# A change to a kernel

A Trainium2 kernel in raw Bass. Each change is traced through the code before it is run; then its result is given, and at the end why.

## The inputs

From the reference program:

~~~python
D_MODEL = 1024
BATCH = 1
SEQ = 512
DEPTH = 1
MIX_WIDTH = D_MODEL
POOL_WIDTH = D_MODEL // 4
POOL_WINDOWS = (2, 4, 8, 16)
POOL_GROUP = POOL_WIDTH // len(POOL_WINDOWS)
HEAD_DIM = 64
ATTN_WIDTH = MIX_WIDTH - POOL_WIDTH
N_HEADS = ATTN_WIDTH // HEAD_DIM
DILATED_CONFIGS = ((128, 1), (512, 4), (2048, 16))
BLOCK = 128
ROPE_THETA = 10000.0
IN_WIDTH = POOL_WIDTH + 3 * ATTN_WIDTH
_FF_RAW = -(-8 * D_MODEL // 3)
D_FF = ((_FF_RAW + 255) // 256) * 256
EPS = 1e-6
CHUNK = 64
Q_BLOCK = 128
H_DIFF = 4
H_FOX = 6
H_CHUNK = 6
N_PREV_CHUNKS = 8
REL_CLIP = 128
D_FF_2 = 2816
CONV_WIDTH = 3
PLE_DIM = 256
NEG_INF = -1e30
W_DIFF = H_DIFF * HEAD_DIM
W_FOX = H_FOX * HEAD_DIM
W_CHUNK = H_CHUNK * HEAD_DIM
MIX_WIDTH_2 = W_DIFF + W_FOX + W_CHUNK
IN_SIZES = (W_DIFF,) * 5 + (W_FOX,) * 3 + (H_FOX,) + (W_CHUNK,) * 3
IN_COLS = sum(IN_SIZES)
IN_SPLITS = tuple(int(c) for c in np.cumsum(IN_SIZES)[:-1])
_drawn_inputs = setup_inputs
def setup_inputs(seed=0):
    out = dict(first_inputs(seed))
    for name, value in second_inputs(seed + 1).items():
        if name != "x":
            out[name + "_2"] = value
    return out
def setup_inputs(seed=0):
    import zlib
    import numpy as np
    out = dict(_drawn_inputs(seed))
    spreads = {}
    factors = {'qk_gain_2': 3.888,
     'lam_params_2': 8.0,
     'subln_gain_2': 5.3,
     'rel_bias_2': 8.0,
     'conv_b_2': 6.306,
     'ln_ple_2': 38.568,
     'ln_ffn_2': 3.699}
    for name, (base, spread) in spreads.items():
        noise = np.random.default_rng([zlib.crc32(name.encode()), seed]).standard_normal(out[name].shape)
        drawn = base * np.exp(spread * noise) if base else spread * noise
        out[name] = __import__('jax').numpy.asarray(drawn.astype(out[name].dtype))
    for name, factor in factors.items():
        out[name] = (out[name] * factor).astype(out[name].dtype)
    return out
~~~

## The kernel

This version passes the check below. Parts that the changes do not touch are left out, as marked.

~~~python
from contextlib import ExitStack
import numpy as np
import concourse.bass as bass
from concourse import mybir
P = 128
S = 512
T = S // P
D = 1024
KB = D // P
FF = 2816
MT = FF // P
HD = 64
# ... lines 13 to 37 left out
POOL_PARTS = 4
# ... lines 39 to 56 left out
def norm_steps(b):
    if b == 0:
        return [("pre", 0), ("pre", 1), ("hook", 0), ("turned", 0), ("pre", 2), ("turned", 1), ("pre", 3), ("turned", 2),
                ("turned", 3)]
    first = [("post", 0), ("post", 1), ("pre", 0), ("pre", 1), ("hook", 0)]
    if b == 4:
        return first + [("post", 2), ("turned", 0), ("post", 3), ("pre", 2), ("turned", 1), ("pre", 3), ("turned", 2),
                        ("hook", 1), ("turned", 3)]
    return first + [("turned", 0), ("turned", 1), ("post", 2), ("post", 3), ("hook", 1), ("pre", 2), ("pre", 3),
                    ("turned", 2), ("turned", 3)]
# ... lines 67 to 90 left out
SHIFTS = [{"act": {"S": 0.6, "T": -0.12, "out_rows": -1.8, "split": -0.42, "values": -0.12},
           "all": {"N": -0.12, "PV": 1.24, "T": -0.12, "mean": 1.5},
           "dve": {"out_rows": -0.88, "split_rest": -0.3},
           "pool": {"N": 0.6, "mean": -2.42, "pool_d": -0.9, "split_lo": -1.2}},
          {"act": {"S": 0.12, "exp": 0.72, "od_square": 0.9, "out_rows": 0.3},
           "all": {"PV": -1.0, "values": 0.18},
           "dve": {"N": -0.78, "turn": 0.42},
           "pool": {"N": -0.6, "zeros": -5.6}}]
class Slots:
    RANK = {kind: i for i, kind in enumerate((
        "split", "exp", "proj", "poolproj", "values", "square", "early rows", "zeros", "N", "N2", "mix",
        "split_lo", "out", "mixT", "T", "T2", "early sum", "S", "E", "PV", "PVd", "decay", "poolmix",
        "od_square", "combine", "table", "mask", "widen", "mean", "pool_d", "decay_ln", "decay_log", "decay_abs", "lam_sum",
        "lam_exp", "lam", "sum", "rows", "turn", "split_rest", "out_rows"))}
# ... lines 105 to 109 left out
    def add(self, n, *steps):
        self.at.setdefault(n, []).extend(steps)
    def in_order(self):
        self.pos = {}
        for n in sorted(self.at):
            for i, s in enumerate(self.at[n]):
                self.pos[s] = n + 0.02 * self.rank(s) + 1e-5 * i
        return sorted(self.pos, key=self.pos.get)
def mixer_plan(chunks, units, diff_maps, tables, outs, late):
    b = int(diff_maps > 0)
    slots, first = Slots({k for k, chunk in enumerate(chunks) if chunk[0] == "d"}), {}
    n = loads = 0
    def low_parts(load, n, shared):
        for i, later in enumerate((0, 0) if shared else ((0, 1, 2, 2), (0, 0, 0, 1))[b]):
            slots.add(n + later, ("split_lo", load, i))
        if shared:
            slots.add(n + 1, ("split_rest", load, 1))
    for k, chunk in enumerate(chunks):
        first[k] = n
        if k == 0 and diff_maps:
            for i, tile in enumerate(FIRST_TILES):
# ... lines 131 to 138 left out
        for half in range(1 if chunk[0] == "pool" else 2):
            loads += 1
            for i in range(2):
                slots.add(n + i + 0, ("split", loads, i))
            low_parts(loads, n, diff_maps and loads >= 12)
            for t in range(2 * POOL_PARTS if chunk[0] == "pool" else T):
                slots.add(n, ("poolproj", k, t // POOL_PARTS, t % POOL_PARTS) if chunk[0] == "pool" else ("proj", k, half, t))
                n += 1
    end = n
    slots.add(6, ("zeros",))
    ready = {}
    if not diff_maps:
        slots.add(first[2], ("lam_sum",))
        slots.add(first[2] + 2, ("lam_exp",))
        slots.add(first[2] + 4, ("lam",))
    for k, chunk in enumerate(chunks):
        kind = chunk[0]
        if kind == "pool":
            n = first[k] + POOL_PARTS
            for m in range(2):
                for step in [("widen", m, j) for j in range(2 + 2 * m)] + [("mean", m, 0), ("mean", m, 1), ("pool_d", m)]:
                    slots.add(n, step)
                    n += 1
                slots.add(n + 2, ("poolmix", m))
            continue
        normed = kind in ("d", "fox", "chk")
        for t in range(T):
            n = first[k] + T + t
            if kind in ("qkv", "fox", "chk"):
                slots.add(n + 0, ("values", k, t))
            if normed:
                slots.add(n, ("square", k, t))
                slots.add(n + 0, ("sum", k, t))
            slots.add(n + {"d": 2, "fox": 1, "chk": 1}.get(kind, 0), ("rows", k, t))
        if chunk == ("fox", 0):
            slots.add(n + 2, ("decay_abs",))
            slots.add(n + 3, ("decay_ln",), ("decay_log",))
            slots.add(n + 5, ("decay",))
        if kind in ATTENDED:
            queries = n + {"d": 3, "fox": 2, "chk": 2}.get(kind, (2, 1)[b])
            keys = queries + (kind == "d")
            slots.add(queries, ("turn", k, 0))
            slots.add(keys, ("turn", k, 1))
            ready[maps_of(chunk)[0] // 2] = keys + (4 if chunk == ("fox", 0) else 2)
    at = -1
    for n, (m, t) in enumerate(units):
        at = max(at + 1, ready[m // 2])
        slots.add(at, ("S", m, t))
        for step in tables.get(n, ()):
            slots.add(at + 1, step)
        if m >= diff_maps:
            slots.add(at + 1, ("N", m, t))
            slots.add(at + 4, ("T", m, t))
            slots.add(at + 4, ("E", m, t))
            if t == 0:
                slots.add(at + 0 + (6 if diff_maps or m == units[-1][0] else 7 if m == units[-1][0] - 4 else 5), ("PV", m))
        else:
            slots.add(at + 1, ("exp", m, t))
        if m < diff_maps and m % 2:
            slots.add(at + 1, ("N2", m // 2, t))
            slots.add(at + 2, ("mix", m // 2, t))
            slots.add(at + (4, 5)[b], ("T2", m // 2, t))
            if t == 0 and m % 4 == 3:
                n = max(at + 5, end + 1) + m // 4
                slots.add(n, ("PVd", m // 4), ("od_square", m // 4), ("combine", m // 4))
                slots.add(n + (5, 2)[m // 4], ("mixT", m // 4))
    for j in range(2):
        for k in range(RB):
            slots.add(first[8 + j] + 4 + 2 * k if diff_maps else end - 4 + 2 * j + k, ("out_rows", j, k))
        slots.add(end, ("split", loads + 1, j))
        if diff_maps:
            slots.add(end, ("split_lo", loads + 1, j))
        else:
            slots.add(end + 1 + j, ("split_rest", loads + 1, j))
    if diff_maps:
        slots.add(end, ("split_rest", loads + 1, 1))
    for i, n in enumerate(outs):
        slots.add(end + n, ("out", i // 2, i % 2))
    steps = slots.in_order()
    pos = slots.pos
    for i, (step, mark) in enumerate(late):
        pos[step] = pos[mark] - 1e-3 + 1e-6 * i if mark in pos else 1e6 + i
# ... lines 221 to 229 stand in the diff
    units = sum([units_of(c) for c in chunks if c[0] in ATTENDED], [])
    late = [(("out", 0, 2), ("poolmix", 1)), (("out", 0, 3), None), (("out", 1, 2), None), (("out", 1, 3), None)]
    return chunks, units, mixer_plan(chunks, units, 0, {}, (0, 2, 4, 6), late)
def block2_plan():
    chunks = [("fox", i) for i in range(3)] + [("chk", i) for i in range(3)] + [("d", h) for h in range(4)] + [("dv",)]
    units = sum([units_of(c) for c in chunks if c[0] in ATTENDED], [])
    tables = {}
    for i in range(2, 10):
        n = units.index((12 + i if i < 8 else 2 * (i - 8) + 1, 0))
        tables.setdefault(n, []).append(("table", i))
        if i < 6:
            tables.setdefault(n + 2, []).append(("mask", i))
    late = [(("out", 0, 2), ("mixT", 1)), (("out", 1, 2), ("mixT", 1)), (("out", 0, 3), None), (("out", 1, 3), None)]
    return chunks, units, mixer_plan(chunks, units, 8, tables, (1, 3, 4, 6), late)
class Counts:
    def __init__(self, steps, base):
        self.of, self.n = {}, dict(base)
        for s in steps:
            self.of[s] = dict(self.n)
            kind = s[0]
            if kind in ("proj", "out") or kind == "poolproj" and s[3] == POOL_PARTS - 1:
                self.n["product"] += 1
            if kind == "rows" or kind == "poolproj" and s[3] == POOL_PARTS - 1:
                self.n["bank"] += 1
            if kind in ("turn", "PV", "PVd", "mixT", "decay", "poolmix"):
                self.n["shared"] += 1
            if kind in ("turn", "S", "sum", "E", "N", "N2", "mix", "PV", "out_rows"):
                self.n[kind] += 1
            if kind in ("T", "T2"):
                self.n["turned"] += 1
# ... lines 260 to 267 stand in the diff
    N_OUT, N_DOWN, N_UP = D // (RB * P), MT // RB, 2 * (MT // 2)
    N_ROWS = N_OUT - 2
    C_OUT1 = 2 * PAIRS + 1
    C_UP1 = C_OUT1 + N_OUT
    C_DOWN1 = C_UP1 + 4
    C_MIX2 = C_DOWN1 + N_DOWN
    C_OUT2 = C_MIX2 + 2 * len(chunks2)
    C_UP2 = C_OUT2 + N_OUT
    C_DOWN2 = C_UP2 + 2 * WHOLE
    C_PP = C_DOWN2 + N_DOWN
    C_GATE = C_PP + 1
    C_END = C_GATE + GATE_LOADS
    G_OUT1 = n1.n["product"] - 2 * T
    G_UP1 = G_OUT1 + T * N_OUT
    G_DOWN1 = G_UP1 + 8
    G_MIX2 = G_DOWN1 + T * N_DOWN
    n2 = Counts(steps2, {**n1.n, "product": G_MIX2})
    G_OUT2 = n2.n["product"] - 2 * T
    G_UP2 = G_OUT2 + T * N_OUT
    G_DOWN2 = G_UP2 + 4 * WHOLE
    G_PP = G_DOWN2 + T * N_DOWN
    G_GATE = G_PP + T
    class Mixer:
        pass
    mixers = []
    for b, (cnt, steps, chunks, units, c0, norm) in enumerate(((n1, steps1, chunks1, units1, 0, 0),
                                                               (n2, steps2, chunks2, units2, C_MIX2, 2))):
        m = Mixer()
        m.b, m.cnt, m.steps, m.chunks, m.c0, m.norm = b, cnt, steps, chunks, c0, norm
        m.c_out = (C_OUT1, C_OUT2)[b]
        m.orders = (orders1, orders2)[b]
        m.g_out = cnt.n["product"] - 2 * T
        m.unit = {s[1:]: cnt.of[s]["S"] for s in steps if s[0] == "S"}
        m.chunk_of_map = {map_: k for k, c in enumerate(chunks) if c[0] in ATTENDED for map_ in maps_of(c)}
        m.loads, m.load_at, m.consumed, m.bank_free, m.work_free, m.ring_at = [], {}, [], {}, {}, {}
        bank_free, work_free = {}, 0
        for k, chunk in enumerate(chunks):
            for half in range(1 if chunk[0] == "pool" else 2):
                m.load_at[k, half] = len(m.loads)
                m.loads.append((k, KH * half, KB if chunk[0] == "pool" else KH))
                last = ("poolproj", k, 1, POOL_PARTS - 1) if chunk[0] == "pool" else ("proj", k, half, T - 1)
                m.consumed.append(cnt.of[last]["product"] + 1)
            for t in range(2 if chunk[0] == "pool" else T):
                m.bank_free[k, t] = bank_free.get(t)
                bank_free[t] = cnt.of[("poolproj", k, t, POOL_PARTS - 1) if chunk[0] == "pool" else ("rows", k, t)]["bank"] + 1
            m.work_free[k] = work_free
            if chunk[0] in ATTENDED:
                work_free = cnt.of["turn", k, 1]["shared"] + 1
                m.ring_at[k] = len(m.ring_at)
        m.bank_end = bank_free
        m.values_hi = {}
        for s in steps:
            if s[0] == "values":
                m.values_hi[s[1:]] = len(m.values_hi) + 1 + 24 * b
        m.buffer_free, turned = {}, {}
        for s in steps:
            if s[0] == "T":
                turned[m.unit[s[1:]]] = cnt.of[s]["turned"] + 1
            if s[0] == "T2":
                turned[m.unit[2 * s[1] + 1, s[2]]] = cnt.of[s]["turned"] + 1
        for key, u in m.unit.items():
            m.buffer_free[key] = turned.get(u - NPROB)
        m.mixed_free = {m.unit[2 * s[1], s[2]] + NPROB: cnt.of[s]["mix"] + 1 for s in steps if s[0] == "mix"}
        m.pt_set, m.pt_free, users = {}, {}, []
        for map_, t in units:
            diff = b == 1 and map_ < 8
            if t == T - 1 and not diff:
                m.pt_set[map_] = len(users) % 2
# ... lines 336 to 352 stand in the diff
    for m in mixers:
        for n, (k, kb0, kbs) in enumerate(m.loads):
            dmas[m.c0 + n] = len(columns(m.chunks[k]))
    def raw_count(c):
        return 16 * sum(dmas[c % 2:c + 1:2])
    def more_dmas(b, slot):
        first = (C_UP1, C_UP2)[b]
        c = first + (slot - first) % 2
        return raw_count(c) - (8 * c + 16 - 8 * (c % 2))
    def turn_of(mx, k, key):
        base = 6 * (mx.ring_at[k] % 2) + key
        return P * key, (base, base + 3), {"qkv": 0, "d": 0, "fox": 2, "chk": 4}[mx.chunks[k][0]] + key
    def tile_of_map(mx, m):
        return 6 * (mx.ring_at[mx.chunk_of_map[m]] % 2) + 3 * (m % 2)
    def ring_free(mx, k):
        earlier = [j for j, at_ in mx.ring_at.items() if at_ == mx.ring_at[k] - 2]
        return mx.unit[maps_of(mx.chunks[earlier[0]])[1], 0] + 1 if earlier else 0
    def value_pair(mx, k):
        return {"qkv": 0, "fox": 0, "chk": 3}[mx.chunks[k][0]] + mx.chunks[k][1]
    def pair_map(mx, pair):
        return 8 * mx.b + 2 * pair
    def table_of_map(m):
        return 6 + m // 2 if m < 8 else None if m < 14 else m - 14
    def mix_place(mx, m):
        return 2 + (m - 8 * mx.b) // 2, HD * (m % 2)
    def sum_column(h, t):
        return 2 * T * (h // 2) + 2 * t + h % 2
    def td_blocks(t):
        first = (9, 7, 4, 0)[t]
        return slice(first, first + t + 1)
    with ExitStack() as ctx:
        def sb(name, shape, dt=F32):
            return ctx.enter_context(nc.sbuf_tensor(name, shape, dt))
        def sem(name):
            return ctx.enter_context(nc.semaphore(name))
        x = sb("x", [P, T, D])
        h_hi = sb("h_hi", [P, KB, S], F32R)
        h_lo = sb("h_lo", [P, KB, S], F32R)
        w_raw = sb("w_raw", [P, 2, CHUNK])
        w_hi = sb("w_hi", [P, 2, CHUNK], F32R)
        w_lo = sb("w_lo", [P, 2, CHUNK], F32R)
        ident = sb("ident", [P, P])
        nid = sb("nid", [P, 6], F32R)
        y_ss = sb("y_ss", [P, 2 * T])
        y_rs = sb("y_rs", [P, 2 * T])
        x_ss = sb("x_ss", [P, 5 * T])
        x_rs = sb("x_rs", [P, 5 * T])
        den = sb("den", [P, 8])
        neg_max = sb("neg_max", [P, 8])
        rden = sb("rden", [P, 8])
        qk_ss = sb("qk_ss", [P, 4, 4])
        qk_rs = sb("qk_rs", [P, 4, 4])
        half_neg = sb("half_neg", [P, 2 * T])
        gcol = sb("gcol", [P, 8])
        lam = sb("lam", [P, 8])
        den_c = sb("den_c", [P, 2 * T])
        rs_c = sb("rs_c", [P, 2 * T])
        den_d = sb("den_d", [P, 4 * T])
        gate_bias = sb("gate_bias", [P, 6])
        pool_inv = sb("pool_inv", [P, 2, 16])
        pool_gain = sb("pool_gain", [P, 2])
        decay = sb("decay", [P, 2, T, 6])
        arena_kib = 108
        sb("spare", [P, 97])
        sb("arena", [P, int(arena_kib * KIB) // 4])
        arena_start = nc.sbuf_base - int(arena_kib * KIB)
        ps = ctx.enter_context(nc.psum_tensor("ps", [P, 8, 512], F32))
        def at(name, kib, shape, dt=F32):
            assert kib * KIB + int(np.prod(shape[1:])) * 4 <= arena_kib * KIB, name
            return nc.alloc_sbuf_tensor_at(name, shape, dt, offset=arena_start + int(kib * KIB))
        hid = at("hid", 0, [P, MT, S])
        st_hi = at("st_hi", 44, [P, 2, RB, S], F32R)
        st_lo = at("st_lo", 52, [P, 2, RB, S], F32R)
        y_scaled = at("y_scaled", 60, [P, 2, D])
        h_tok = at("h_tok", 68, [P, 2, D])
        junk = at("junk", 76, [P, D])
        act_gate = at("act_gate", 80, [P, 2, S])
        act_val = at("act_val", 84, [P, 2, S])
        p_tok = at("p_tok", 88, [P, T, 256])
        pT = at("pT", 92, [P, RB, S])
# ... lines 433 to 440 left out
        w_sum = [at(f"w_sum{i}", kib, [P, KH, P]) for i, kib in enumerate((56, 58, 104, 106))]
        p1, p35, p5 = (at(name, kib, [P, 2, HALF]) for name, kib in (("p1", 88), ("p35", 90), ("p5", 92)))
        t_sums = [at(f"t_sum{i}", 20 + 4 * i, [P, KH, HALF]) for i in range(4)]
        t_hi = [at(f"t_hi{i}", kib, [P, KH, HALF], F32R) for i, kib in enumerate((60, 68, 76))]
        t_lo = [at(f"t_lo{i}", kib, [P, KH, HALF], F32R) for i, kib in enumerate((64, 72, 84))]
        t3_lo = at("t3_lo", 88, [P, KH, HALF], F32R)
        t4_hi = at("t4_hi", 98.5, [P, KH, HALF], F32R)
        t4_lo = [at(f"t4_lo{i}", kib, [P, KH // 2, HALF], F32R) for i, kib in enumerate((96, 106))]
# ... lines 449 to 451 left out
        mixT = at("mixT", 0, [P, KB, S])
        work = at("work", 16, [P, T, CW])
        vs = at("vs", 20, [P, 3, T, 2, P], F32R)
        out_hi = [[at(f"out_hi{b}{j}", kib, [P, RB, S], F32R) for j, kib in enumerate(((24, 58), (24, 20))[b])] for b in range(2)]
        out_lo = [[at(f"out_lo{b}{j}", kib, [P, RB, S], F32R) for j, kib in enumerate(((66, 62), (28, 36))[b])] for b in range(2)]
# ... lines 457 to 459 left out
        pt_hi = at("pt_hi", 82, [P, 2, 13, P], F32R)
        pt_lo = at("pt_lo", 95, [P, 2, 13, P], F32R)
# ... lines 462 to 515 left out
        biased = sem("biased")
# ... lines 517 to 591 left out
        def gate_pieces(j, t):
            return [(i, at_, wide, G_GATE + T * j + t + (1 if at_ == 0 else 2))
                    for i, (c, t2, at_, wide) in enumerate(GATE_PIECES) if j == 2 * c + 1 and t == t2]
# ... lines 595 to 685 left out
        def _(sp):
# ... lines 687 to 707 left out
            def out_chunks(w, c0, b):
                for j, c in enumerate(OUT_ORDER[b]):
                    load(c0 + j, (c0 + j) % 2, rows(w)[c], rows=True)
            def mixed_pairs(w, c0):
# ... lines 712 to 721 left out
                with sp.Fori(1, N_MIXED) as q:
                    for half, (sem_, value) in enumerate(((gate_w_sums, 4 * q), (gate_w_lo, gate_pieces_done(q - 1, 2)))):
# ... lines 724 to 728 left out
            def blocks(gate, up):
                for i in range(2):
                    for e, w in enumerate((gate, up)):
                        load(C_UP1 + 2 * i + e, (C_UP1 + e) % 2, cols(w, CW * i))
                for e, w in enumerate((gate, up)):
                    sp.wait_ge(lo_done, 4 * (C_UP1 + e + 3))
                    sp.dma_start(by_cols((C_UP1 + e) % 2)[0], cols(w, 2 * CW)).then_inc(raw_block[e], 16)
                with sp.Fori(1, N_BLOCK // 2) as i:
                    for e, w in enumerate((gate, up)):
# ... lines 738 to 789 left out
            for i, (c, t, at_, wide) in enumerate(GATE_PIECES):
# ... lines 791 to 795 left out
        def _(pool):
# ... lines 797 to 833 left out
            def mixer(mx):
                own_n, own_d = mx.cnt.of[mx.steps[0]]["N"], 0
                for s in mx.orders["pool"]:
# ... lines 837 to 844 left out
                    elif kind == "combine":
# ... lines 846 to 854 left out
                    elif kind == "N2":
                        h, t = s[1:]
                        u, col = mx.unit[2 * h, t], sum_column(h, t)
# ... lines 858 to 861 left out
                    elif kind == "N":
                        u, kn = mx.unit[s[1:]], P * (s[2] + 1)
# ... lines 864 to 867 left out
                    elif kind == "table":
                        i = s[1]
                        last = max(mx.unit[m, 0] for m in range(20) if table_of_map(m) == i - 2)
                        pool.wait_ge(biased, last + 1)
# ... lines 872 to 956 left out
            pool.wait_ge(shared_filled, n1.n["shared"])
# ... lines 958 to 981 left out
            pool.wait_ge(shared_filled, n2.n["shared"])
# ... lines 983 to 996 left out
        def _(act):
# ... lines 998 to 1021 left out
            def norm(b, post, g_y, hooks):
                for kind, t in norm_steps(b):
# ... lines 1024 to 1036 left out
                    elif kind == "turned":
# ... lines 1038 to 1041 left out
            def values_hi(mx, k, t):
                act.wait_ge(products_done, mx.cnt.of["proj", k, 1, t]["product"] + 1)
                if value_pair(mx, k) >= 3:
                    earlier = pair_map(mx, value_pair(mx, k) - 3) + 1
                    act.wait_ge(shared_filled, mx.cnt.of["PV", earlier]["shared"] + 1)
                act.activation(values(mx, k, t)[0], value_columns(t), ACT.Copy).then_inc(v_hi_done, 1)
            def mixer(mx):
                of_block[0] = mx.b
                for s in mx.orders["act"]:
# ... lines 1051 to 1061 left out
                    elif kind == "turn":
# ... lines 1063 to 1066 left out
                        act.wait_ge(shared_filled, of["shared"] + 1)
# ... lines 1068 to 1071 left out
                        if j == 0:
                            act.wait_ge(turn_hi_done, 2 * (of["turn"] + 1))
# ... lines 1074 to 1077 left out
                    elif kind == "exp" or kind == "S" and not (mx.b and s[1] < 8):
                        u, kn = mx.unit[s[1:]], P * (s[2] + 1)
# ... lines 1080 to 1084 left out
                        act.wait_ge(biased, u + 1)
                        act.activation(p, p, ACT.Exp, bias=neg_max[:, u % 8:u % 8 + 1], scale=-1.0,
                                       accum_out=total).then_inc(exp_done, 1)
                    elif kind == "T":
                        m, t = s[1], s[2]
                        act.wait_ge(prob_turned, of["turned"] + 1)
                        if t == T - 1 and mx.pt_free[m]:
                            act.wait_ge(shared_filled, mx.pt_free[m])
                        act.activation(pt_hi[:, mx.pt_set[m], t:4 * t + 1:3, :],
                                       ps[:, mx.bank[s], 0:P * (t + 1)].rearrange("p (j n) -> p j n", n=P), ACT.Copy)\
                            .then_inc(pt_hi_done, 1)
                    elif kind == "T2":
                        h, t = s[1], s[2]
                        act.wait_ge(prob_turned, of["turned"] + 1)
# ... lines 1099 to 1103 left out
                    elif kind == "PV":
                        act.wait_ge(shared_filled, of["shared"] + 1)
                        act.activation(tmp[0:HD, :], ps[HD:P, mx.bank[s], :], ACT.Copy).then_inc(pv_low_done, 1)
                    elif kind == "out_rows":
                        j, k, c = s[1], s[2], OUT_ORDER[mx.b][s[1]]
                        if k == 0:
                            act.wait_ge(scores_done, mx.unit[(9, 13)[mx.b], 0] + 1)
                            act.wait_ge(shared_filled, mx.cnt.of["PV", pair_map(mx, (3, 5)[mx.b]) + 1]["shared"] + 1)
                            act.wait_ge(shared_read, mx.cnt.of["PV", pair_map(mx, 2 * c - 1) + 1]["shared"] + 1)
                        act.activation(out_hi[mx.b][j][:, k, :], mixT[:, RB * c + k, :], ACT.Copy).then_inc(out_hi_done, 1)
                    elif kind == "od_square":
                        act.wait_ge(shared_filled, mx.cnt.of["PVd", s[1]]["shared"] + 1)
                        act.activation(tmp[:, :], ps[:, mx.bank["PVd", s[1]], :], ACT.Square, scale=0.125)\
# ... lines 1117 to 1120 left out
                    elif kind == "decay_abs":
                        act.wait_ge(decay_in, 1)
                        act.activation(decay[:, 1, :, :], decay[:, 1, :, :], ACT.Exp).then_inc(decay_exp, 1)
                    elif kind == "decay_ln":
                        act.wait_ge(decay_sum, 1)
                        act.activation(decay[:, 1, :, :], decay[:, 1, :, :], ACT.Ln).then_inc(decay_ln, 1)
                    elif kind == "decay":
                        act.wait_ge(ft_zeroed, 1)
                        act.wait_ge(shared_filled, of["shared"] + 1)
# ... lines 1130 to 1166 left out
            def block_swiglu():
# ... lines 1168 to 1220 left out
                def period(p, e, last=False):
# ... lines 1222 to 1226 left out
                    if last:
# ... lines 1228 to 1233 left out
                    if last:
# ... lines 1235 to 1245 left out
                    if last:
# ... lines 1247 to 1254 left out
                    if last:
# ... lines 1256 to 1262 left out
                    if not last:
# ... lines 1264 to 1269 left out
                period(N_BLOCK - 2, 0, last=True)
                act.wait_ge(part_done, parts_done(N_BLOCK - 1, 3))
            def conv_swiglu(c0, g0, hid0):
# ... lines 1273 to 1322 left out
                def mixed_pair(q, e, first=False, last=False):
                    i = q + WHOLE
                    if last:
# ... lines 1326 to 1356 left out
                    if last:
# ... lines 1358 to 1367 left out
                    if not last:
# ... lines 1369 to 1394 left out
                mixed_pair(q, 1, last=True)
# ... lines 1396 to 1407 left out
            row_products((mixT, 0), N_OUT, C_OUT1, G_OUT1,
                         [(shared_read, n1.of["poolmix", 1]["shared"] + 1)], start=2, used=mixers[0].first_rows,
                         last_ready=[(shared_read, n1.n["shared"])])
# ... lines 1411 to 1415 left out
            row_products((mixT, 1), N_OUT, C_OUT2, G_OUT2,
                         [(shared_read, n2.of["PV", 19]["shared"] + 1)], start=2, used=mixers[1].first_rows,
                         last_ready=[(shared_read, n2.n["shared"])])
# ... lines 1419 to 1440 left out
        def _(dve):
# ... lines 1442 to 1450 left out
            def norm(b, post, g_y, hooks, between=None):
                for kind, t in norm_steps(b):
# ... lines 1453 to 1482 left out
                    elif kind == "turned":
# ... lines 1484 to 1508 left out
            def rows_of_projection(mx, s):
# ... lines 1510 to 1533 left out
                else:
                    r = mx.cnt.of["sum", k, t]["sum"]
                    if mx.chunks[k] == ("fox", 0):
                        dve.tensor_tensor(decay[:, 0, t, :], bank[:, 384:390], gate_bias[:, :], ALU.add)
# ... lines 1538 to 1546 left out
            def lower_parts(mx, s, of):
                key, bank = s[2], mx.bank[s]
                col, tiles, g = turn_of(mx, s[1], key)
                dve.wait_ge(zeros_set, mx.b + 1)
                for i, tile in enumerate(tiles):
                    rows, others = head_rows(i)
                    dve.wait_ge(turn_hi_done, 2 * of["turn"] + i + 1)
                    low = ring[others, tile, :] if key else ring[rows, tile + 2, :]
# ... lines 1555 to 1558 left out
            z_gate, e_gate = decay[:, 0, :, :], decay[:, 1, :, :]
            def decay_abs(mx):
                gates = max(mx.cnt.of[s]["bank"] for s in mx.steps if s[0] == "rows" and mx.chunks[s[1]] == ("fox", 0))
# ... lines 1562 to 1564 left out
            def combine(mx, pair):
                bank = ps[:, mx.bank["PVd", pair], :].rearrange("p (n d) -> p n d", d=HD)
# ... lines 1567 to 1575 left out
            def biased_scores(mx, m, t):
                u, kn = mx.unit[m, t], P * (t + 1)
# ... lines 1578 to 1591 left out
                if mx.buffer_free.get((m, t)):
                    dve.wait_ge(prob_turned, mx.buffer_free[m, t])
                dve.tensor_tensor_reduce(out=prob[:, u % NPROB, 0:kn], in0=ps[:, mx.bank["S", m, t], 0:kn], in1=table, scale=-1.0,
                                         scalar=BIG, op0=ALU.add, op1=ALU.min, accum_out=neg_max[:, u % 8:u % 8 + 1])\
                    .then_inc(biased, 1)
            def mixer(mx):
                for s in mx.orders["dve"]:
# ... lines 1599 to 1606 left out
                    elif kind == "poolmix":
                        dve.wait_ge(shared_filled, of["shared"] + 1)
                        dve.tensor_scalar(mixT[:, s[1], :], ps[:, mx.bank[s], :], pool_gain[:, s[1]:s[1] + 1], None, ALU.mult)\
                            .then_inc(shared_read, 1)
                    elif kind == "mixT":
                        dve.wait_ge(shared_filled, of["shared"] + 1)
                        dve.tensor_scalar(mixT[:, s[1], :], ps[:, mx.bank[s], :], gcol[:, 6:7], None, ALU.mult)\
                            .then_inc(shared_read, 1)
                    elif kind == "turn":
                        lower_parts(mx, s, of)
                    elif kind == "out_rows":
                        j, k, c = s[1], s[2], OUT_ORDER[mx.b][s[1]]
                        dve.wait_ge(out_hi_done, 4 * mx.b + 2 * j + k + 1)
                        dve.tensor_tensor(out_lo[mx.b][j][:, k, :], mixT[:, RB * c + k, :],
# ... lines 1621 to 1647 left out
                    elif kind == "decay":
# ... lines 1649 to 1651 left out
                    elif kind == "combine":
                        combine(mx, s[1])
                    elif kind == "S":
                        biased_scores(mx, s[1], s[2])
                    elif kind == "N":
                        u = mx.unit[s[1:]]
                        dve.wait_ge(exp_done, u + 1)
                        dve.reciprocal(rden[:, u % 8:u % 8 + 1], den[:, u % 8:u % 8 + 1]).then_inc(rden_done, 1)
                    elif kind == "N2":
                        u = mx.unit[2 * s[1], s[2]]
                        dve.wait_ge(exp_done, u + 2)
                        dve.reciprocal(rden[:, u % 8:u % 8 + 1], den[:, u % 8 + 1:u % 8 + 2]).then_inc(second_rden, 1)
                    elif kind == "mix":
                        u, kn = mx.unit[2 * s[1], s[2]], P * (s[2] + 1)
# ... lines 1666 to 1669 left out
                    elif kind == "E":
                        m, t = s[1:]
                        bank, blocks = mx.bank["T", m, t], slice(t, 4 * t + 1, 3)
                        dve.wait_ge(pt_hi_done, mx.cnt.of["T", m, t]["turned"] + 1)
                        dve.tensor_tensor(pt_lo[:, mx.pt_set[m], blocks, :],
                                          ps[:, bank, 0:P * (t + 1)].rearrange("p (j n) -> p j n", n=P),
                                          pt_hi[:, mx.pt_set[m], blocks, :].bitcast(F32), ALU.subtract)\
                            .then_inc(pt_lo_done, 1)
                    elif kind == "PV":
                        kb, low = mix_place(mx, s[1])
                        dve.wait_ge(pv_low_done, of["PV"] + 1)
                        dve.tensor_tensor(mixT[low:low + HD, kb, :], ps[0:HD, mx.bank[s], :], tmp[0:HD, :], ALU.add)\
# ... lines 1682 to 1705 left out
            def block_swiglu(st0):
# ... lines 1707 to 1733 left out
                def begin():
# ... lines 1735 to 1747 left out
                    for n, name in enumerate(("S1", "A11", "A12", "S4")):
                        lo(name, 0, n + 1)
                    for n, name in enumerate(("A22", "S2")):
# ... lines 1751 to 1766 left out
                def period(p, e, last=False, first=False):
# ... lines 1768 to 1773 left out
                    if last:
# ... lines 1775 to 1781 left out
                    if last:
# ... lines 1783 to 1787 left out
                    lo("S3", 1 - e, round_done(p + 2, 2 if last else 4))
# ... lines 1789 to 1796 left out
                    if last:
# ... lines 1798 to 1804 left out
                    if not last:
# ... lines 1806 to 1829 left out
                period(N_BLOCK - 2, 0, last=True)
# ... lines 1831 to 1840 left out
            def conv_swiglu(c0, g0, st0):
# ... lines 1842 to 1869 left out
                def turned_lo(n):
                    dve.wait_ge(t_hi_done2, n)
                    if n == 4:
                        for i, low in enumerate(t4_lo):
# ... lines 1874 to 1893 left out
                def whole_pair(i):
# ... lines 1895 to 1909 left out
                    else:
                        for n, name in enumerate(("A11", "S1", "A12", "S4")):
# ... lines 1912 to 1925 left out
                def mixed_pair(q, e, first=False, last=False):
                    i = q + WHOLE
                    if last:
# ... lines 1929 to 1948 left out
                    if last:
                        for quarter in range(4):
                            split_lo(C_DOWN2, C_DOWN2 % 2, quarter)
                    else:
                        for n, name in enumerate(("A11", "S1", "A12")):
# ... lines 1954 to 1964 left out
                mixed_pair(N_MIXED - 1, 1, last=True)
# ... lines 1966 to 1974 left out
            dve.wait_ge(shared_read, n1.n["shared"])
            dve.wait_ge(lo_done, 4 * (C_OUT1 + 2))
            row_products((mixT, 0), N_OUT, C_OUT1, G_OUT1, 0, start=2)
# ... lines 1978 to 1983 left out
            dve.wait_ge(shared_read, n2.n["shared"])
            dve.wait_ge(lo_done, 4 * (C_OUT2 + 2))
            row_products((mixT, 1), N_OUT, C_OUT2, G_OUT2, N_ROWS + N_DOWN, start=2)
# ... lines 1987 to 2007 left out
        def _(pe):
            def products(out_, pairs, first=True, last=True):
                for n, (s_hi, s_lo, m_hi, m_lo) in enumerate(pairs):
                    pe.matmul(out_, s_hi, m_hi, start=first and n == 0, stop=False, skip_group_check=True)
                    pe.matmul(out_, s_hi, m_lo, start=False, stop=False, skip_group_check=True)
                    mm = pe.matmul(out_, s_lo, m_hi, start=False, stop=last and n == len(pairs) - 1,
                                   skip_group_check=True)
                return mm
            def turn(b, t):
# ... lines 2017 to 2021 left out
            def turn_ahead(b, t):
                for t2 in ((), (2,), (3,), ())[t]:
                    turn(b, t2)
# ... lines 2025 to 2036 left out
            def by_semaphore(name):
                return {"biased": biased, "pt_lo": pt_lo_done, "pt_hi": pt_hi_done, "shared": shared_read}[name]
# ... lines 2039 to 2057 left out
            def mixer(mx):
                for s in mx.orders["pe"]:
                    kind, of = s[0], mx.cnt.of[s]
                    if kind == "proj":
                        k, half, t = s[1:]
                        n = mx.load_at[k, half]
                        if (k, half, t, mx.b) == (0, 0, 0, 0):
                            turn(0, 0)
                            turn(0, 1)
                        if k == 0 and mx.b == 1 and (half, t) in ((1, 1), (0, 2)):
                            turn(mx.norm, 3 - half)
# ... lines 2069 to 2090 left out
                    elif kind == "poolproj":
# ... lines 2092 to 2099 left out
                        mm = products(ps[:, m, :], [(hi[:, i, col], lo[:, i, col], h_hi[:, i, :], h_lo[:, i, :])
                                                    for i in range(per * part, per * part + per)],
                                      first=part == 0, last=part == POOL_PARTS - 1)
                        if part == POOL_PARTS - 1:
                            mm.then_inc(products_done, 1)
                    elif kind == "out":
# ... lines 2106 to 2108 left out
                        def ready(k, half):
# ... lines 2110 to 2113 left out
                            elif j == 0 and k == 0:
                                name, count = mx.bank_last[2 * t + half]
# ... lines 2116 to 2118 left out
                    elif kind == "turn":
# ... lines 2120 to 2126 left out
                    elif kind == "mixT":
                        pe.wait_ge(shared_read, mx.cnt.of["PVd", s[1]]["shared"] + 1)
# ... lines 2129 to 2132 left out
                    elif kind == "poolmix":
# ... lines 2134 to 2137 left out
                    elif kind == "decay":
# ... lines 2139 to 2141 left out
                        for t in range(T):
                            for j in range(t + 1):
                                mm = pe.matmul(ps[0:6, bank, P * t:P * t + P], decay[:, 0, j, :],
# ... lines 2145 to 2147 left out
                    elif kind == "S":
# ... lines 2149 to 2151 left out
                        if t == T - 1:
                            pe.wait_ge(shared_read, mx.cnt.of["turn", k, 1]["shared"] + 1)
                            pe.wait_ge(queries_copied, mx.cnt.of["turn", k, 0]["queries"] + 1)
                            if fox:
                                pe.wait_ge(shared_read, mx.cnt.of["decay",]["shared"] + 1)
# ... lines 2157 to 2163 left out
                    elif kind in ("T", "T2"):
                        if kind == "T":
                            u = mx.unit[s[1:]]
                            pe.wait_ge(normed, mx.cnt.of[("N",) + s[1:]]["N"] + 1)
                        else:
                            u = mx.unit[2 * s[1] + 1, s[2]]
# ... lines 2170 to 2174 left out
                    elif kind == "PV":
# ... lines 2176 to 2178 left out
                        pe.wait_ge(pt_lo_done, mx.cnt.of["E", m, 0]["E"] + 1)
                        bank = own_bank(mx, s)
                        for j in range(T):
                            v, later, blocks = vs[:, (pair + 1) % 3, j, hh, :], slice(P * j, S), slice(4 * j, 3 * j + 4)
                            pe.matmul(ps[:, bank, later], v, pt_hi[:, mx.pt_set[m], blocks, :], start=j == 0, stop=False,
                                      skip_group_check=True)
                            mm = pe.matmul(ps[:, bank, later], v, pt_lo[:, mx.pt_set[m], blocks, :], start=False,
                                           stop=j == T - 1, skip_group_check=True)
                        mm.then_inc(shared_filled, 1)
                    elif kind == "PVd":
                        pe.wait_ge(bank_read, mx.cnt.of["rows", mx.chunks.index(("dv",)), T - 1]["bank"] + 1)
                        pe.wait_ge(pt_hi_done, mx.cnt.of["T2", 2 * s[1] + 1, 0]["turned"] + 1)
# ... lines 2191 to 2199 left out
            def row_tile(t, rows_hi, rows_lo, slot, first, last, ready=None, by_halves=False):
                _, hi, lo = by_rows(slot)
                tok = slice(P * t, P * t + P)
                for n in range(2 * RB):
# ... lines 2204 to 2212 left out
                    mm = pe.matmul(bank, rows_lo[:, k, tok], hi[:, k, col], start=False,
                                   stop=last and k == RB - 1, skip_group_check=True)
                return mm
            def row_products(n, c0, st0, b, start=0, order=range(T), bank_waits={}, between={}):
                def chunk(j, jslot, first=False):
# ... lines 2218 to 2220 left out
                    for t in (order if first else range(T)):
                        if first:
                            if t in between:
                                between[t]()
                            for s, v in bank_waits.get(t, ()):
# ... lines 2226 to 2231 left out
                for late, t in LAST_TILES:
# ... lines 2233 to 2238 left out
                    if late and t >= 2:
                        turn(b, t - 2)
                    row_tile(t, st_hi[:, j % 2], st_lo[:, j % 2], (c0 + j) % 2, False, late == 1, ready)\
                        .then_inc(products_done, 1)
            def up_products(c0, b, gate_read, gate0, hid0, small_turns=None):
                def of_half(which, m, half):
                    _, hi, lo = by_cols((c0 + which) % 2)
                    tok, col = slice(256 * half, 256 * half + 256), slice(P * m, P * m + P)
                    for q in range(4):
                        if m == 0 and half == 0:
                            pe.wait_ge(lo_done, 4 * (c0 + which) + q + 1)
                        mm = products(ps[:, 2 * which + m, tok],
                                      [(hi[:, k, col], lo[:, k, col], h_hi[:, k, tok], h_lo[:, k, tok])
                                       for k in (2 * q, 2 * q + 1)], first=q == 0, last=q == 3)
# ... lines 2253 to 2263 left out
                for which in range(2):
                    for m in range(2):
                        of_half(which, m, 0)
                        if which == 1 and m == 0:
                            turn(b, 2)
                            turn(b, 3)
# ... lines 2270 to 2277 left out
            def part(bank, name, e, rows_hi, rows_lo, first, count, weights=None):
                pe.wait_ge(piece_lo, count)
                hi, lo = weights or (piece(w_hi, name, e), piece(w_lo, name, e))
                products(bank, [(hi[:, k, :], lo[:, k, :], rows_hi[:, k, :], rows_lo[:, k, :]) for k in range(KH)],
                         first=first, last=True).then_inc(part_done, 1)
# ... lines 2283 to 2321 left out
            def gate_part_of(name, e, bank, rows_hi, rows_lo, first, count):
# ... lines 2323 to 2325 left out
                products(gate_acc(bank, e), [(hi[:, k, :], lo[:, k, :], rows_hi[:, k, :], low[k]) for k in range(KH)],
                         first=first, last=True).then_inc(gate_part, 1)
            def mixed_pair(q, e, first=False, last=False):
# ... lines 2329 to 2353 left out
                for half in range(2):
                    mm = products(ps[:, 3, :], [(hi[:, k, P:CW], lo[:, k, P:CW], h_hi[:, k, :], h_lo[:, k, :])
                                                for k in range(KH * half, KH * half + KH)], first=half == 0, last=half == 1)
                    if half:
                        mm.then_inc(val_part, 1)
                    if half == (0 if last else 1):
# ... lines 2360 to 2363 left out
            def mixed_products():
# ... lines 2365 to 2368 left out
                mixed_pair(N_MIXED - 1, 1, last=True)
# ... lines 2370 to 2406 left out
            for j in range(GATE_LOADS):
                c, half = divmod(j, 2)
                _, hi, lo = gate_weights((C_GATE + j) % 2)
                for t in range(T):
# ... lines 2411 to 2415 left out
                    for i, at_, wide, _ in pieces:
# ... lines 2417 to 2419 left out
                        mm = products(gate_bank(c, t, at_, wide),
                                      [(h_hi[:, KH * half + k, tok], h_lo[:, KH * half + k, tok], hi[:, k, col], lo[:, k, col])
                                       for k in range(KH)], first=half == 0, last=half == 1)
                        if half or i == pieces[-1][0]:
                            mm.then_inc(products_done, 1)
_INS = ['x', 'ln_pre_mix', 'w_in', 'w_pool', 'pool_scale', 'w_out', 'ln_post_mix', 'ln_pre_ffn', 'w_gate',
# ... lines 2426 to 2450 left out
def kernel(**inputs):
# ... lines 2452 to 2454 left out
    given = {name: np.ascontiguousarray(inputs[name]) for name in _INS}
    dist = np.arange(P)[:, None] - (np.arange(S)[None, :] - (S - P))
    rel = np.asarray(inputs["rel_bias_2"])[0]
    given["rel_table"] = np.ascontiguousarray(rel[:, np.clip(dist, -P, P) + P].transpose(1, 0, 2))
    given.update(_constants())
    arrays, A = {}, {}
    for name, a in given.items():
# ... lines 2462 to 2467 left out
~~~

## The check

Each version is built for the chip and then run in the instruction-level simulator with its race detector on. The run must end, and the outputs must be finite and agree with the reference within bounds. A version can fail by a data race, a semaphore race, a deadlock, NaN or inf, wrong values, a read of memory that it has not written, or a refusal by the build. The simulator fills memory that was never written with NaN and refuses most reads of bytes that still belong to an earlier tile.

## Change 1, to the kernel above

~~~diff
--- before.py
+++ after.py
@@ -221,9 +221,10 @@
     for s in pos:
         pos[s] += SHIFTS[b].get("all", {}).get(s[0], 0)
     steps = sorted(pos, key=pos.get)
-    orders = {e: sorted(pos, key=lambda s: pos[s] + SHIFTS[b].get(e, {}).get(s[0], 0)) for e in ("act", "dve", "pool")}
+    when = {e: {s: pos[s] + SHIFTS[b].get(e, {}).get(s[0], 0) for s in pos} for e in ("act", "dve", "pool")}
+    orders = {e: sorted(pos, key=when[e].get) for e in when}
     orders["pe"] = steps
-    return steps, orders
+    return steps, orders, when
 def block1_plan():
     chunks = [("qkv", p) for p in range(PAIRS)]
     chunks.append(("pool",))
@@ -260,8 +261,8 @@
             if kind == "turn" and s[2] == 0:
                 self.n["queries"] += 1
 def two_blocks_kernel(nc, A, out):
-    chunks1, units1, (steps1, orders1) = block1_plan()
-    chunks2, units2, (steps2, orders2) = block2_plan()
+    chunks1, units1, (steps1, orders1, when1) = block1_plan()
+    chunks2, units2, (steps2, orders2, when2) = block2_plan()
     counted = dict.fromkeys(("product", "bank", "shared", "turned", "turn", "queries", "S", "sum", "E", "N", "N2", "mix", "PV",
                              "combine", "out_rows"), 0)
     n1 = Counts(steps1, counted)
@@ -336,17 +337,22 @@
                 m.pt_free[map_] = users[-2] if len(users) >= 2 else None
                 users.append(cnt.of["PV", map_]["shared"] + 1)
         m.plain_users = users
-        takers = [s for s in steps if s[0] in ("S", "T", "T2", "turn", "PV", "PVd", "mixT", "decay", "poolmix")]
-        m.bank, m.returned, given = {}, {}, []
+        when = (when1, when2)[b]
+        m.bank, m.returned, given, free_at = {}, {}, dict.fromkeys(range(4, 8)), dict.fromkeys(range(4, 8), -1.0)
         for s in steps:
+            if s[0] == "out" and s[2] >= 2:
+                for half in range(2):
+                    free_at.pop(2 * s[2] + half, None)
             if s[0] in ("S", "T", "T2", "turn", "PV", "PVd", "mixT", "decay", "poolmix"):
-                m.bank[s] = 4 + (len(given) - len(takers)) % 4
-                m.returned[s] = given[-4] if len(given) >= 4 else None
-                given.append(("biased", m.unit[s[1:]] + 1) if s[0] == "S" else
-                             ("pt_lo", cnt.of[("E",) + s[1:]]["E"] + 1) if s[0] == "T" else
-                             ("pt_hi", cnt.of[s]["turned"] + 1) if s[0] == "T2" else
-                             ("shared", cnt.of[s]["shared"] + 1))
-        m.bank_last = {m.bank[s]: given[n] for n, s in enumerate(takers)}
+                bank = min(free_at, key=free_at.get)
+                m.bank[s], m.returned[s] = bank, given[bank]
+                given[bank] = (("biased", m.unit[s[1:]] + 1) if s[0] == "S" else
+                               ("pt_lo", cnt.of[("E",) + s[1:]]["E"] + 1) if s[0] == "T" else
+                               ("pt_hi", cnt.of[s]["turned"] + 1) if s[0] == "T2" else
+                               ("shared", cnt.of[s]["shared"] + 1))
+                last = ("E",) + s[1:] if s[0] == "T" else ("combine", s[1]) if s[0] == "PVd" else s
+                free_at[bank] = when["act" if s[0] == "T2" else "dve"][last]
+        m.bank_last = given
         m.first_rows = cnt.of["out", 0, T - 1]["product"] + 1 - m.g_out
         mixers.append(m)
     dmas = [1] * C_END
~~~

### Trace

1. The diff in order.
 - `mixer_plan`: the three engine sort keys become a dictionary `when`, also returned. No buffer is touched.
 - `two_blocks_kernel`: unpacks `when1`, `when2`.
 - The bank loop: PSUM banks 4 to 7 for S, T, T2, turn, PV, PVd, mixT, decay and poolmix no longer rotate. The bank with the smallest `free_at` is taken, `m.returned[s]` is that bank's last release, and banks 4 to 7 drop out when `out` claims them.
 - `m.bank_last` becomes `given`, keyed by bank.

2. Names and types. `block1_plan` returns `chunks, units, mixer_plan(...)`, so the third item is now a 3-tuple, and the new unpacking matches it. `orders[e]` sorts `pos` by the same number as the old lambda, with the same stable ties, so the act, dve and pool streams are unchanged. `orders["pe"] = steps` is unchanged too. `b` is the loop variable of the mixers loop, so `(when1, when2)[b]` is defined.

3. Do all lookups in `when` exist? For T the key is `("E", m, t)`, added in the same branch as T. For PVd it is `("combine", m // 4)`, added with PVd. The rest use `s` itself. All are in `pos`, and every `when[e]` covers all of `pos`. No KeyError.

4. First trips. `free_at` is {4: -1, 5: -1, 6: -1, 7: -1}, and `min` returns the first of equals, so the first taker gets bank 4 with `returned` None. Its release position is positive, since the first turn follows eight projection tiles of chunk 0. The next takers get 5, 6 and 7, also None. The fifth waits for the smallest of four releases. The old code also gave None to its first four takers, but began at another bank.
 Can a None taker hit a bank still read from the norm's transposes or, for block 2, from the down products? Chunk 0's projections run over all four token tiles before its turn. They need `h_hi` and `h_lo` of all tokens, which come from the norm's turned tiles, themselves derived from the down sums. The exact waits in `proj` and `turn` are left out. The data dependency covers all four banks alike, whichever taker comes first.

5. A middle trip. Suppose the holders are bank 4: S released at dve 30.4, bank 5: T with E at 30.5, bank 6: S at 31.4, bank 7: PV at 31.7. A new T takes bank 4 and gets `returned = ("biased", u + 1)`, then writes `given[4] = ("pt_lo", ...)`. Each `given[bank]` is the release of the immediately preceding user of that bank. Does that name the last reader?
 - S: `biased_scores` reads the bank and increments `biased`.
 - T: ACT reads and increments `pt_hi_done`. DVE's E waits on it, reads, and increments `pt_lo_done`, so the DVE release covers ACT.
 - PV: ACT copies the low half, then DVE waits `pv_low_done` and adds.
 - turn: DVE waits `turn_hi_done` before its part.
 - T2: ACT's `pt_hi` count, the release named before the change too.
 - PVd: the name `shared` with its own count is unchanged. The body of `combine` is left out.
 The PSUM page of the Trainium skill wants different engines kept apart by bank and quadrant. The completion wait on the same bank's last reader does that.

6. Do the counts fit the semaphores? `by_semaphore` maps biased, pt_lo, pt_hi and shared, and the new `given` uses only those four. The count expressions are identical to the removed ones. The waits stay `>=` on cumulative counters, and no increment is added.

7. The `out` accumulators. `("out", j, t)` with t = 2 holds banks 4 and 5, and with t = 3 banks 6 and 7. In block 1 `out 0 2` sits 1e-3 before `poolmix 1`, so banks 4 and 5 are popped and poolmix takes 6 or 7. In block 2 `out 0 2` and `out 1 2` precede `mixT 1`; the second pop uses a default of None and does nothing. `out 0 3` is at 1e6 plus an index, after every taker, so `min` never sees an empty dictionary. A PV shifted by 1.24 past `out 0 2` would also be kept to 6 and 7. Closed.

8. `bank_last[2 * t + half]`. `given` keeps entries of popped banks, so bank 4 still names its last user before `out 0 2`. All four banks have had users, so unpacking `name, count` never meets None. By the end of the loop banks 6 and 7 hold poolmix or mixT and the other late user, which is what `out 0 3` must await.

9. Deadlock. PE step X waits for a release at the smallest position among four holders. At most three holders are among the last three takers, so some holder is at least four takers old, and the minimum is no later than its release. The wait is for work scheduled early. Could a DVE release stand behind a DVE step that needs X? That needs four outstanding releases all later than X's own reading. S is read in about the slot it is issued, and E and PV within a slot or two. For T2 an ACT position is compared with DVE ones, but both use the same slot scale with shifts below 1.3. No cycle appears.

10. Did the old rotation order something else, such as `tmp`? ACT's PV waits only for `shared_filled` before writing `tmp[0:HD]`, while DVE's PV of the previous map reads `tmp`. In block 1, the case `7` puts PV at at + 8.24 + 0.48 = 8.72, after E of the next map at 8.46, so `pt_lo_done` would not cover it. The next PV on ACT is near 10.7 or later, and before it ACT runs exp steps that wait `biased >= u + 1` for S units around slot 9, whose DVE step at about 9.46 follows the PV read. DVE completes in order (strict FIFO on the TensorE page of the Trainium skill), so `biased` covers it. For the last map, E at 4.46 against the previous PV at 2.72 covers it. In block 2, PV moves by -1.0, which is easier.

11. `tmp` in `od_square`: the two PVd steps are separated by differential units whose exp steps wait on `biased`. The exact slots depend on left-out lines, so this stays a small residue.

12. Weighing. No certain fault emerges. The riskiest new access is a taker writing a bank chosen out of rotation while its former reader is busy. It is closed by `m.bank[s], m.returned[s] = bank, given[bank]`. The remaining risk is an ordering the rotation gave implicitly, a data race or less likely a deadlock. The forecast is a pass.

Verdict before the run: it passes the check (chance of passing: 80 in 100).

### Result

The version passed the check.

## Why change 1 passed

A near version deadlocked:

~~~text
DeadlockException: Deadlock detected!
simulate(): machine quiescent with 31 timeline(s) still parked — deadlock:
  core 0 I-1997: parked on SemWait { wait: SyncWait { sync_type: semaphore, id: 144, ant_name: Some("shared_read"), wait_mode: sem_ge_imm, wait_value: Some(26), wait_reg: None }, receive_overhead_ns: 8 }
  core 0 I-201: parked on SemWait { wait: SyncWait { sync_type: semaphore, id: 123, ant_name: Some("lo_done"), wait_mode: sem_ge_imm, wait_value: Some(64), wait_reg: None }, receive_overhead_ns: 0 }
[cut]
~~~

From that version to this one:

~~~diff
--- before.py
+++ after.py
@@ -341,4 +341,7 @@
         m.bank, m.returned, given, free_at = {}, {}, dict.fromkeys(range(4, 8)), dict.fromkeys(range(4, 8), -1.0)
         for s in steps:
+            if s[0] == "out" and s[2] >= 2:
+                for half in range(2):
+                    free_at.pop(2 * s[2] + half, None)
             if s[0] in ("S", "T", "T2", "turn", "PV", "PVd", "mixT", "decay", "poolmix"):
                 bank = min(free_at, key=free_at.get)
~~~

The fragile place is the hand-over of PSUM banks 4 and 5 to the out sums. On its first use a tile takes `name, count = mx.bank_last[2 * t + half]`, which for `t = 2` means banks 4 and 5. `bank_last` is `given` after the whole loop, so the bank's last taker must stand before the sum in PE order. Block 1 puts `("out", 0, 2)` just before `("poolmix", 1)`.

Without the `free_at.pop` lines, `min(free_at, key=free_at.get)` could hand bank 4 or 5 to a taker behind the sum. PE would then wait for a read of a product that PE itself issues later.

The near version's message fits. I-1997 is parked on `shared_read` at 26. Block 1 has 12 turn, 12 PV and 2 poolmix steps, and 26 is exactly the last of these releases. The message names neither the engine nor the bank, and ACT also waits for 26, in the first wait of its `row_products((mixT, 0), ...)` after the mixer, so PE at the out step is not shown. `lo_done` at 64, which is `4 * (C_OUT1 + 3)` with `C_OUT1` = 13, is likely a load stalled behind it.

With the pop at `s[2] >= 2`, later takers get only banks 6 and 7, and `given[4]` and `given[5]` stay at earlier users. Each other reuse waits on `given[bank]`, the previous user's release. The rule comes from the code; the message supports it.

On a chip. No chip run of this version is shown, and a pass in the simulator leaves that open.

The trace in hindsight. Steps 7 and 8 decided it: the popped banks, and `given` keeping its earlier entries. Step 9, "some holder is at least four takers old" and "That needs four outstanding releases", is false after the pop: only banks 6 and 7 are open, so two suffice. Step 10, "at + 8.24 + 0.48 = 8.72", is false by the printed `RANK`: PV has index 19, hence 0.38 and 8.62; E comes to 8.36 rather than 8.46 and, for the last map, 4.36 rather than 4.46; 2.72 should be 2.62, and the S step at "about 9.46" has index 17 and comes to 9.34. The order it argued survives. The `rank` body is left out. Steps 4, 5 and 11 rested partly on left-out lines for the norm, `combine` and the slots of `od_square`. The pass settles these doubts for the simulator only.

To carry over. When a fixed rotation of PSUM banks becomes a choice by predicted release, check that no bank is given to a step that stands, in the PE order, after the long-lived sum that claims it and waits for its last user.
